# A change to a kernel

A Trainium2 kernel in raw Bass. Each change is traced through the code before it is run; then its result is given, and at the end why.

## The inputs

From the reference program:

~~~python
D_MODEL = 1024
BATCH = 1
SEQ = 512
DEPTH = 2
DEC_BATCH = 8
DEC_SEQ = 1
PAST_LEN = 256
PAGE_SIZE = 128
HEAD_DIM = 64
N_HEADS_A = D_MODEL // HEAD_DIM
N_HEADS_B = D_MODEL // HEAD_DIM
N_KV_B = N_HEADS_B // 4
DILATED = ((128, 1), (512, 4), (2048, 16))
N_DIL = len(DILATED)
BLOCK = 128
ROT_DIM = HEAD_DIM // 4
ROPE_THETA = 500000.0
N_GROUPS = 4
EXPERTS_PER_GROUP = 8
N_EXPERTS = N_GROUPS * EXPERTS_PER_GROUP
TOP_K = 2
D_EXPERT = D_MODEL // 4
N_A_LAYERS = DEPTH // 2
N_B_LAYERS = DEPTH - N_A_LAYERS
SB_BIAS_MIN = 2.0
SB_BIAS_MAX = 8.0
RMS_EPS = 1e-6
NEG_INF = -1e30
kernel_name = "yoco_stickbreak_dilated_hmoe_step"
~~~

The reference program's inputs, by name, type and shape:

~~~text
x_prompt: float32 [1, 512, 1024]
x_sample: float32 [8, 1, 1024]
cache_kv_a: float32 [1, 20, 128, 2, 16, 64]
cache_kv_b1: float32 [8, 128, 2, 4, 64]
cache_kv_b2: float32 [8, 256, 2, 4, 64]
cache_kv_b3: float32 [8, 256, 2, 4, 64]
page_table: int32 [8, 2]
g_attn: float32 [2, 1024]
g_ffn: float32 [2, 1024]
w_qkv_a: float32 [1, 1024, 3072]
w_o_a: float32 [1, 1024, 1024]
sb_bias: float32 [1, 16]
g_kv: float32 [1024]
w_kv_b: float32 [1024, 1536]
k_norm_b: float32 [3, 64]
w_q_b: float32 [1, 1024, 3072]
q_norm_b: float32 [1, 3, 64]
w_o_b: float32 [1, 1024, 1024]
w_router_group: float32 [2, 1024, 4]
b_router_group: float32 [2, 4]
w_router_expert: float32 [2, 1024, 32]
b_router_expert: float32 [2, 32]
w_gate: float32 [2, 32, 1024, 256]
w_up: float32 [2, 32, 1024, 256]
w_down: float32 [2, 32, 256, 1024]
~~~

## The kernel

This version passes the check below. Parts that the changes do not touch are left out, as marked.

~~~python
import math
from contextlib import ExitStack, contextmanager
import numpy as np
import concourse.bass as bass
from concourse import mybir
F32 = mybir.dt.float32
I32 = mybir.dt.int32
ALU = mybir.AluOpType
ACT = mybir.ActivationFunctionType
AX_X = mybir.AxisListType.X
ds = bass.ds
D = 1024
SEQ, DEC = 512, 8
TOK = SEQ + DEC
HALF = TOK // 2
TILES = [(t, 128) for t in range(SEQ // 128)] + [(SEQ // 128, DEC)]
NT = len(TILES)
KT = D // 128
HD = 64
NH = D // HD
NPAIR = NH // 2
PAST, PAGE = 256, 128
# ... lines 23 to 26 left out
NKV = NH // 4
NDIL = 3
KQ = 5 * HD
NG, NE, EPG = 4, 32, 8
FE = D // 4
CAP = 64
# ... lines 33 to 59 left out
    half = HD // 8
# ... lines 61 to 89 left out
        self.sem, self.total, self.n, self.base = sem, 0, 0, 0
# ... lines 91 to 105 left out
def flat(ap):
    return ap.rearrange("p a b -> p (a b)")
# ... lines 108 to 120 left out
def build(nc, a, outs):
# ... lines 122 to 130 left out
    with ExitStack() as ctx:
        def sb(name, shape, dt=F32, to=ctx):
            return to.enter_context(nc.sbuf_tensor(name, shape, dt))
        live, ended = [[]], []
        def sem(name):
            live[-1].append(nc.alloc_semaphore(name=name))
            return live[-1][-1]
# ... lines 138 to 146 left out
        ps = ctx.enter_context(nc.psum_tensor("ps", [128, 8 * 512], F32))
        def bank(b, n=1):
            return ps[:, 512 * b:512 * (b + n)]
        cst = sb("cst", [128, NFIRST])
        x = sb("x", [128, NT, D])
        oT = sb("oT", [128, NPAIR, TOK])
        def C(name):
            return cst[:, CONST[name][0]:CONST[name][1]]
        ident, ones = C("ident"), C("ones")
        s_act, s_dve, s_pool = sem("act_steps"), sem("dve_steps"), sem("pool_steps")
        act_do, dve_do, pool_do = Steps(s_act), Steps(s_dve), Steps(s_pool)
# ... lines 158 to 163 left out
        router = sb("router", [128, KT * (NG + NE) + NG + NE + KT])
        wr = router[:, 0:KT * (NG + NE)].rearrange("p (k n) -> p k n", k=KT)
        rb = router[:, KT * (NG + NE):(KT + 1) * (NG + NE)]
        r_gain = router[:, (KT + 1) * (NG + NE):]
        s_r, s_wr, s_ahead, s_copied = [], [], [], []
        SQUARED = (NT - 2, NT - 1)
        def router_of_layer(layer):
            s_r.append(sem(f"router_in{layer}"))
            s_wr.append(sem(f"router_scaled{layer}"))
            s_ahead.append(sem(f"x_turned_ahead{layer}"))
            s_copied.append(sem(f"x_copied_ahead{layer}"))
        def load_router(eng, layer):
            eng.dma_start(router[:, :], a["router"][layer]).then_inc(s_r[layer], 16)
        def scale_router(dve, layer):
            dve.wait_ge(s_r[layer], 16)
            nc.vector.tensor_tensor(wr[:, :, :], wr[:, :, :], r_gain.unsqueeze(2).to_broadcast([128, KT, NG + NE]),
                                    ALU.mult).then_inc(s_wr[layer], 1)
        def keep_busy(n, b):
# ... lines 182 to 190 stand in the diff
            for k in range(KT):
                last = nc.tensor.transpose(dst[:, k, 0:rows], x[0:rows, t, k:D:KT], ident[0:rows, 0:rows])
            return last
        class Norm:
# ... lines 195 to 204 left out
            def square(self, act, t, junk):
                rows = TILES[t][1]
                if t:
                    act.wait_ge(self.s_ms, t)
                elif self.k:
                    act.wait_ge(last_norm[0].s_rstd, NT)
                nc.scalar.activation(junk[0:rows, :], x[0:rows, t, :], ACT.Square, scale=D ** -0.5,
                                     accum_out=ss[0:rows, t:t + 1]).then_inc(self.s_ms, 1)
# ... lines 213 to 219 left out
        norm = first_norm = Norm([])
        class OutProjection:
# ... lines 222 to 240 left out
            def add(self, dve, turn, i, at=6):
# ... lines 242 to 244 left out
                nc.vector.tensor_tensor(xh, xh, bank(at + n)[0:TILES[t][1], :], ALU.add).then_inc(self.s_added, 1)
            def added(self, t):
                return self.total + 2 if t == NT - 1 else self.total - 2 * (NT - 1) + 2 * t + 2
        PIECE = 2 * D
# ... lines 249 to 285 left out
        UW = HD + KQ
# ... lines 287 to 316 left out
        xnT = sb("xnT_a", [128, KT, TOK], to=phA)
# ... lines 318 to 340 left out
        HK = KT // 2
# ... lines 342 to 349 left out
        with ExitStack() as ph, nc.Block() as block:
            qkvT = sb("qkvT", [128, 3, TOK], to=ph)
# ... lines 352 to 358 left out
            osum, junk = oh_a[:, 0, :], flat(qkvT)[:, 0:D]
# ... lines 360 to 362 left out
            ptf = sb("ptf", [128, 2, DEC * NCH], to=ph)
            zs = sb("zs", [128, NCH, DEC, NH], to=ph)
            spare = wA[:, 0].rearrange("p k n -> p (k n)")
            ws, sps = spare[:, 0:NCH * 128], spare[:, NCH * 128:2 * NCH * 128]
# ... lines 367 to 373 stand in the diff
            xn, idle, junk0 = vres[:, 12:14, :], vres[:, 14, 0:640], vres[:, 15, :]
            def rows_of_x(t):
                return a["x_prompt"][0, 128 * t:128 * t + 128, :] if t < 4 else a["x_sample"][:, 0, :]
            def turned_bank(t):
# ... lines 378 to 405 left out
            def _(sp):
                def load_x(t):
                    sp.dma_start(x[0:TILES[t][1], t, :], rows_of_x(t)).then_inc(s_x[t], 16)
# ... lines 409 to 411 left out
                sp.dma_start(cst[:, 0:128], a["const"][:, 0:128]).then_inc(s_ident, 16)
                sp.dma_start(gain_a[:, :], a["gain_cols_a"]).then_inc(s_ident, 16)
# ... lines 414 to 473 left out
            def _(pe):
                def turn_in(t):
                    rows = TILES[t][1]
                    pe.wait_ge(s_xn, t + 2)
                    if t >= 2:
                        pe.wait_ge(s_ev, t - 1)
                    for k in range(KT):
                        last = nc.tensor.transpose(turned_bank(t)[:, k, 0:rows], xn[0:rows, t % 2, k:D:KT], ident[0:rows, 0:rows])
                    last.then_inc(s_tp, 1)
                def project(m, n, halves=(0, 1)):
# ... lines 484 to 487 left out
                    for h in halves:
# ... lines 489 to 493 left out
                        if n == 0:
                            pe.wait_ge(s_ev, (2, 4)[h] if m == 0 else (3, NT)[h])
# ... lines 496 to 539 left out
                pe.wait_ge(s_xn, 1)
                for _ in range(5):
                    nc.tensor.matmul(bank(4), idle[:, 0:128], idle[:, 128:640], start=True, stop=True)
                pe.wait_ge(s_ident, 32)
# ... lines 544 to 563 left out
                for n in range(NPAIR):
# ... lines 565 to 586 left out
                    else:
# ... lines 588 to 602 left out
                        nc.tensor.matmul(tails[:, 128:256], C("tri"), sps[:, 128:256], start=True, stop=True,
                                         skip_group_check=True).then_inc(s_ct, 1)
# ... lines 605 to 655 left out
                for t in range(2):
                    pe.wait_ge(out_a.s_added, out_a.added(t))
                    turn_tile(t).then_inc(s_ahead[0], 1)
            @block.scalar
            def _(act):
                act_do.on(act)
                def proj_copy(m, n, h):
                    act.wait_ge(s_proj, in_plain(m, n, h))
                    half = SEQ // 2 if m == 0 else HALF
                    nc.scalar.activation(qkvT[:, m, half * h:half * h + half], bank(6 + h)[:, 0:half],
                                         ACT.Copy).then_inc(s_pev, 1)
# ... lines 667 to 674 left out
                def keep_first(n):
# ... lines 676 to 678 left out
                    nc.scalar.activation(first_p, bank(7)[:, 0:HALF], ACT.Copy).then_inc(s_ma, 1)
                def first_queries(n):
                    act.wait_ge(s_mp, NPROD * (n - 1) + 3)
                    nc.scalar.activation(qkvT[:, 0, 0:HALF], bank(7)[:, 0:HALF], ACT.Copy).then_inc(s_ma, 1)
                def key_copy(n):
                    act.wait_ge(s_kvo, 64 * n)
                    act.wait_ge(s_kvt, 2 * n + 1)
                    nc.scalar.activation(flat(kv_tok[:, 0, 0:4, :]), bank(6), ACT.Copy).then_inc(s_kve, 1)
                    nc.scalar.activation(kv_tok[0:DEC, 0, 4, :], ps[0:DEC, 1536 + NZ:1536 + NZ + 128], ACT.Copy).then_inc(s_kve, 1)
                for n in range(NPAIR):
# ... lines 689 to 703 left out
                    nc.scalar.activation(w[:, 0, :], ps[:, 0:NZ], ACT.Copy).then_inc(s_aev, 1)
# ... lines 705 to 711 left out
                for q in range(2):
                    act.wait_ge(s_pv, q + 1)
                    nc.scalar.activation(oh_a[:, q, 512:D], bank(3 * q + 1), ACT.Copy).then_inc(s_oha, 1)
                def square(t):
                    act.wait_ge(out_a.s_added, out_a.added(t))
                    norm.square(act, t, junk)
                square(0)
                act.wait_ge(s_op, 1)
                for q in range(2, 4):
                    nc.scalar.activation(osum[0:DEC, 256 * q:256 * q + 256], bank(0)[32 * q:32 * q + DEC, 0:256], ACT.Copy).then_inc(s_oa, 1)
# ... lines 722 to 726 left out
            def _(dve):
                dve_do.on(dve)
                nc.vector.memset(idle, 0.0).then_inc(s_xn, 1)
                def scaled(t):
                    rows = TILES[t][1]
                    dve.wait_ge(first_norm.s_rstd, t + 1)
                    if t >= 2:
                        dve.wait_ge(s_tp, t - 1)
                    nc.vector.tensor_scalar(xn[0:rows, t % 2, :], x[0:rows, t, :], rs[0:rows, t:t + 1], None, ALU.mult).then_inc(s_xn, 1)
                def copy_turned(t):
                    rows = TILES[t][1]
                    dve.wait_ge(s_tp, t + 1)
                    nc.vector.tensor_tensor(xnT[:, :, 128 * t:128 * t + rows], turned_bank(t)[:, :, 0:rows],
                                            gain_a[:, :].unsqueeze(2).to_broadcast([128, KT, rows]), ALU.mult).then_inc(s_ev, 1)
                scaled(0)
                scaled(1)
                dve.wait_ge(s_ident, 32)
# ... lines 744 to 762 left out
                def kv_copy(n, c):
# ... lines 764 to 766 left out
                    nc.vector.tensor_copy(flat(kv_tok[:, c, 0:4, :]), bank(6)).then_inc(s_kve, 1)
# ... lines 768 to 863 left out
                nc.vector.tensor_copy(oT[:, :, SEQ:TOK], bank(2)[:, 0:DEC * NPAIR].rearrange("p (n b) -> p n b", b=DEC)).then_inc(s_fin, 1)
# ... lines 865 to 877 left out
            def _(pool):
# ... lines 879 to 915 left out
                pool.wait_ge(s_ev, NT)
# ... lines 917 to 938 left out
                for t in range(NT - 2):
                    norm.power(pool, t)
# ... lines 941 to 948 left out
        def moe(layer, norm):
            L = str(layer)
            def lsem(n):
                return sem(f"{n}_{L}")
            over_i = sb("over_i" + L, [1, NOVER + 1], I32, to=phM)
# ... lines 954 to 960 stand in the diff
                more = sb("more" + L, [128, PIECE], to=ph)
                xn = [spare[:, w, :] for w in range(NT - 2)] + [ysb, more[:, 0:D]]
                scratch = sb("scratch" + L, [128, 2, PIECE], to=ph)
                extra = [flat(spare[:, 0:2]), flat(spare[:, 2:4]), flat(gain_rows), oT_flat[:, 0:2 * D], scratch[:, 0], scratch[:, 1]]
# ... lines 965 to 971 left out
                taken = [0, 0]
                def table(half, rows, *shape):
                    lo = taken[half]
                    taken[half] = lo + math.prod(shape)
                    assert taken[half] <= PIECE
                    dims = "abcd"[:len(shape)]
                    return scratch[0:rows, half, lo:taken[half]].rearrange(
                        f"p ({' '.join(dims)}) -> p {' '.join(dims)}", **dict(zip(dims, shape)))
# ... lines 980 to 985 left out
                lg = table(0, 128, NT, NG + NE)
                st = sb("st" + L, [128, 9, NT], to=ph)
                g4 = sb("g4" + L, [128, 3, NT, NG], to=ph)
                el = table(0, 128, NT, NE)
                oh, picked = sb("oh" + L, [128, 2, NT, NE], to=ph), table(1, 128, NT, NE)
                tmp = table(0, 128, NT, NE)
                rank = sb("rank" + L, [128, NT * NE], to=ph)
                own = table(1, 128, 2, NT * NE)
                place = sb("place" + L, [128, 2 * NT], to=ph)
# ... lines 995 to 1000 stand in the diff
                ovm = table(1, 1, NOVER, NE)
                ovf = sb("ovf" + L, [1, NOVER + 1], to=ph)
                oblk = table(1, 128, 2 * NT, NOVER)
                owho = table(1, 128, 2 * NT, 2, NOVER)
                otab = table(1, CAP, 2, NOVER)
# ... lines 1006 to 1011 left out
                at_last, sel, sel_far = [extra[PICKS - NHOME][:, 128 * NT * i:128 * NT * (i + 1)] for i in range(3)]
                at_last = at_last.rearrange("p (c s) -> p c s", s=CAP)
                sel, sel_far = [buf.rearrange("p (t q c) -> p t q c", t=NT, q=2) for buf in (sel, sel_far)]
                sel_turned = sel.rearrange("p t q c -> p (t q c)")[:, 0:TOK]
# ... lines 1016 to 1025 stand in the diff
                s_xt = lsem("xs_half_turned")
                s_xe = [lsem(f"xsT_half_ready{w}") for w in range(2)]
                s_gu = [lsem(f"gate_up_done{q}") for q in range(2)]
                s_si = [lsem(f"silu_ready{q}") for q in range(2)]
                s_h = [lsem(f"h_ready{q}") for q in range(2)]
                s_ht = [lsem(f"h_turned{q}") for q in range(2)]
                s_he = [lsem(f"hT_ready{q}") for q in range(2)]
                s_dn = [lsem(f"down_done{q}") for q in range(2)]
                s_ye = [lsem(f"y_half_copied{q}") for q in range(2)]
                s_yo = [lsem(f"y_stored{w}") for w in range(2)]
                o_in, o_dn, o_ye, o_yo, o_row, o_free = (
                    lsem("over_" + n) for n in ("in", "down", "copied", "stored", "rows", "y_free"))
                s_end, o_back, o_added = lsem("over_all_stored"), lsem("over_rows_back"), lsem("over_rows_added")
                s_sel, s_selt = lsem("picks_ready"), lsem("picks_turned")
                s_parked = lsem("x_samples_parked")
                ROUNDS = NE // 4
# ... lines 1042 to 1048 stand in the diff
                    last.then_inc(sig, 1)
                def copy_half(w, half):
                    return nc.scalar.activation(xsT[w][:, HALFK * half:HALFK * half + HALFK, :].rearrange("p k c -> p (k c)"),
                                                bank(2 + half), ACT.Copy)
                def gate_up(pe, gate, up, q, x, sig):
# ... lines 1054 to 1058 left out
                def turn_h(pe, q, sig, product=False):
                    for f in range(2):
                        out, cols = bank(6 + q)[:, CAP * f:CAP * f + CAP], h[:, q, f:FE:2]
                        if product:
                            last = nc.tensor.matmul(out, cols, ident[0:CAP, 0:CAP], start=True, stop=True)
                        else:
                            last = nc.tensor.transpose(out, cols, ident[0:CAP, 0:CAP])
# ... lines 1066 to 1108 left out
                def _(sp):
# ... lines 1110 to 1119 left out
                    for t, rows in TILES:
                        sp.wait_ge(s_xn, t + 1)
                        sp.dma_start(xn_rows[128 * t:128 * t + rows, :], xn[t][0:rows, :]).then_inc(s_st[0 if t < NT - 2 else NT - 2], 16)
# ... lines 1123 to 1127 left out
                    if layer == 0:
                        sp.wait_ge(s_cleared, 16 * (-(-2 * TOK // 128)))
                    if layer == 0:
                        load_extra(2)
                        load_more()
                        sp.wait_ge(s_l, NT)
# ... lines 1134 to 1164 left out
                    def add_far_rows():
                        sp.wait_ge(s_end, 1)
                        for i, (k, t) in enumerate([(k, t) for k in range(2) for t in range(NT)]):
                            r0, rows = TOK * k + 128 * t, TILES[t][1]
# ... lines 1169 to 1171 left out
                    with further_blocks(sp, lambda: all_down(sp), epilogue=add_far_rows) as (m, _):
                        e = sp.value_load(over_i[0:1, ds(m, 1)], min_val=0, max_val=NE - 1)
                        sp.wait_ge(o_dn, m + 1)
                        for k in range(3):
# ... lines 1176 to 1204 stand in the diff
                    for t in range(NT - 1):
                        later = NT - 1 - t
                        last = nc.tensor.matmul(ranks[:, NE * (t + 1):NE * NT].rearrange("p (u e) -> p u e", u=later), ones,
                                                picked[:, t, :].unsqueeze(1).to_broadcast([128, later, NE]),
                                                start=False, stop=(t == NT - 2), skip_group_check=True)
                    last.then_inc(s_rk, 1)
                    for t, rows in TILES:
                        last = nc.tensor.matmul(bank(5)[0:NE, 0:128], picked[0:rows, t, :], ones[0:rows, :], start=(t == 0), stop=(t == NT - 1))
                    last.then_inc(s_rk, 1)
                    def tables(out, picks, values, width, halves=0):
                        for n, (k, t) in enumerate([(k, t) for k in range(2) for t in range(NT)]):
                            if halves and t == 0:
                                pe.wait_ge(s_at, k + 1)
                            rows, c = TILES[t][1], NT * k + t
# ... lines 1219 to 1270 left out
                    with further_blocks(pe, over_tables) as (m, _):
                        pe.wait_ge(o_in, 48 * m + 48)
                        pe.wait_ge(s_xs[0], 16 * m + 16 * ROUNDS + 16)
                        for k in range(KT):
                            last = nc.tensor.matmul(bank(2)[:, CAP * k:CAP * k + CAP], xs[0:CAP, k:D:KT], ident[0:CAP, 0:CAP],
# ... lines 1276 to 1278 left out
                        gate_up(pe, gate_up_of([over_w[0]]), gate_up_of([over_w[1]]), 0, over_xT[:, :, 0:CAP], s_gu[0])
                        pe.wait_ge(s_h[0], m + NE // 2 + 1)
                        turn_h(pe, 0, s_ht[0], product=True)
                        pe.wait_ge(s_he[0], m + NE // 2 + 1)
                        pe.wait_ge(o_ye, 2 * m + 1)
# ... lines 1284 to 1300 stand in the diff
                    nc.scalar.activation(st[:, 6, :], st[:, 6, :], ACT.Exp).then_inc(s_gx, 1)
                    for half in range(2):
                        act.wait_ge(s_xt, half + 1)
                        copy_half(0, half).then_inc(s_xe[0], 1)
                    def experts(v, n, b, last_pair=False, stored=None):
# ... lines 1306 to 1312 left out
                        else:
                            act.wait_ge(s_selt, 3)
                            nc.scalar.activation(sel_T, sel_turned, ACT.Copy)
# ... lines 1316 to 1329 left out
                    nc.scalar.activation(sel_turned[:, 0:SEQ], bank(2), ACT.Copy).then_inc(s_selt, 1)
                    nc.scalar.activation(sel_turned[:, SEQ:TOK], bank(3)[:, 0:DEC], ACT.Copy).then_inc(s_selt, 1)
                    experts(NE // 2 - 1, ROUNDS - 1, 1, last_pair=True)
                    with further_blocks(act) as (m, _):
                        act.wait_ge(s_xt, m + NE + 1)
                        nc.scalar.activation(over_xT[:, :, 0:CAP], bank(2).rearrange("p (k c) -> p k c", k=KT),
                                             ACT.Copy).then_inc(s_xe[0], 1)
# ... lines 1337 to 1342 left out
                def _(dve):
                    dve_do.on(dve)
                    V = nc.vector
                    def first(p, dst, src, n, mx, ix, eq):
                        tiles = p.stop - p.start
                        shape = [128, tiles, n]
                        dve_do(V.tensor_reduce(st[:, mx, p], src, AX_X, ALU.max))
                        dve_do(V.tensor_tensor(eq, src, st[:, mx, p].unsqueeze(2).to_broadcast(shape), ALU.is_equal))
# ... lines 1351 to 1355 left out
                    def choose(p):
                        tiles = p.stop - p.start
                        ep = el[:, p, :]
                        first(p, g4[:, 0, p], lg[:, p, 0:NG], NG, 0, 1, g4[:, 1, p])
                        dve_do(V.tensor_scalar(g4[:, 1, p], g4[:, 0, p], -NEG, NEG, ALU.mult, ALU.add))
                        dve_do(V.tensor_tensor(ep.rearrange("p t (g e) -> p t g e", g=NG),
                                               lg[:, p, NG:].rearrange("p t (g e) -> p t g e", g=NG),
                                               g4[:, 1, p].unsqueeze(3).to_broadcast([128, tiles, NG, EPG]), ALU.add))
                        first(p, oh[:, 0, p], ep, NE, 2, 3, tmp[:, p, :])
# ... lines 1365 to 1370 stand in the diff
                        dve.wait_ge(norm.s_rstd, t + 1)
# ... lines 1372 to 1388 stand in the diff
                    dve.wait_ge(s_oh, 1)
                    for n, name in enumerate(("gid", "sid")):
                        ins = V.tensor_tensor(who[:, :, :, n, :].rearrange("p c q i -> p c i q"),
                                              oh[:, 0:2].rearrange("p k t (i q) -> p (k t) i q", q=2),
# ... lines 1393 to 1398 left out
                    for k in range(2):
                        c = slice(NT * k, NT * k + NT)
# ... lines 1401 to 1447 left out
                    over_do = Steps(lsem("over_steps"))
# ... lines 1449 to 1514 left out
                def _(pool):
# ... lines 1516 to 1518 left out
                    def gather(v):
                        if v >= 2:
                            pool.wait_ge(s_xt, 2 * v if v > 2 else 2)
                        pool.indirect_dma_start(out=(ysb if v == 1 else xs)[:, :], out_offset=None, in_=xn_rows, in_offset=rows_of(idx, 0, v),
                                                bounds_check=TOK - 1, oob_is_err=False).then_inc(s_xs[v % 2], 16)
                    def scatter(v):
                        for q in range(2):
                            pool.wait_ge(s_ye[q], 2 * v + 3)
                        pool.indirect_dma_start(out=y_rows, out_offset=rows_of(idx, 1, v), in_=ysb[:, :], in_offset=None,
                                                bounds_check=2 * TOK - 1, oob_is_err=False).then_inc(s_yo[v % 2], 16)
# ... lines 1529 to 1535 left out
                    pool.wait_ge(s_cleared, 16 * (-(-2 * TOK // 128)))
# ... lines 1537 to 1553 left out
                    with further_blocks(pool, over_rows_free, count) as (m, _):
# ... lines 1555 to 1558 left out
                        pool.indirect_dma_start(out=xs[0:CAP, :], out_offset=None, in_=xn_rows,
                                                in_offset=bass.IndirectOffsetOnAxis(ap=oidx[:, 0:1], axis=0),
                                                bounds_check=TOK - 1, oob_is_err=False).then_inc(s_xs[0], 16)
# ... lines 1562 to 1564 left out
                        pool.indirect_dma_start(out=y_rows, out_offset=bass.IndirectOffsetOnAxis(ap=oidx[:, 1:2], axis=0),
                                                in_=ysb[0:CAP, :], in_offset=None,
                                                bounds_check=2 * TOK - 1, oob_is_err=False).then_inc(o_yo, 16)
# ... lines 1568 to 1573 left out
            with ExitStack() as ph, nc.Block() as block:
                s_sum, s_act, s_pool, s_x, s_cb = (lsem(n) for n in ("last_pair_done", "act_copied", "y_second_added", "x_steps", "y_added"))
# ... lines 1576 to 1584 left out
                def _(sp):
# ... lines 1586 to 1590 left out
                    for n, cols in enumerate(HALVES):
                        sp.wait_ge(s_cb, END + 1 + n)
                        sp.dma_start(y_prompt[0, 128 * END:128 * END + 128, cols], x[:, END, cols]).then_inc(s_out, 16)
# ... lines 1594 to 1627 left out
                def _(act):
                    for i, t in enumerate(BY_PE):
                        nc.scalar.activation(far_share[:, i, :], ident, ACT.Copy, scale=wts[:, 1, t:t + 1]).then_inc(s_act, 1)
                    for k in range(2):
                        nc.scalar.activation(weigh[:, k, :], ident[0:DEC, 0:DEC], ACT.Copy, scale=wts[0:DEC, k, FEW:FEW + 1]).then_inc(s_act, 1)
                    for t in SHARED:
                        act.wait_ge(s_back[layer][t], 32)
                        nc.scalar.activation(far(t), far(t), ACT.Copy, scale=wts[:, 1, t:t + 1]).then_inc(s_act, 1)
                    act.wait_ge(s_sum, 4)
                    for q in range(4):
                        nc.scalar.activation(x[0:DEC, FEW, 256 * q:256 * q + 256], bank(0)[32 * q:32 * q + DEC, 0:256], ACT.Copy).then_inc(s_act, 1)
                @block.vector
                def _(dve):
# ... lines 1641 to 1667 left out
                    for cols in HALVES:
                        summed(END, 5, cols).then_inc(s_cb, 1)
        @scoped
        def layer_b(norm, next_norm):
            STEPS, STEP0 = (4, 2, 2), (0, 4, 6)
            NSTEP, NPART = sum(STEPS), 8
            UQ, UH, HK = UW // 4, UW // 2, KT // 2
# ... lines 1675 to 1685 left out
            late = sb("late_b", [128, DEC * 2 * NKV * HD], to=phB)
# ... lines 1687 to 1691 left out
            with ExitStack() as ph, nc.Block() as block:
# ... lines 1693 to 1735 left out
                PROD_BANK, TURN_BANK = (0, 2, 6, 4, 2), (4, 2, 6, 4, 2)
                s_lp = sem("b_last_pair_done")
                s_kvo = [sem(f"b_kv_stored{g}") for g in range(NDIL)]
                s_cb, s_xt, s_xc, s_gn, s_gain, s_xs, s_wm, s_ws, s_proj, s_ev, s_rope, s_kk = (
                    sem("b_" + n) for n in ("y_added", "x_turned", "xT_ready", "head_gains_in", "gain_ready",
# ... lines 1741 to 1745 left out
                s_tb, s_tbc, s_qk, s_sev, s_m0, s_mr, s_mo, s_mi, s_nr, s_nn, s_ex, s_tp, s_pta, s_ptd, s_pv, s_oc = (
# ... lines 1747 to 1756 left out
                def _(sp):
# ... lines 1758 to 1760 left out
                    def store_kv(j, g):
                        sp.wait_ge(s_rope, 3 * j + g + 1)
                        out_p, out_s, rows = kv_out[g]
                        for which, src in ((1, vo[:, j % 2, g]), (0, tok[:, g, 0:4, HD:2 * HD])):
                            dst = out_p[0, :, which, j, :]
                            if g:
                                sp.dma_start(dst.rearrange("(i r) e -> i r e", r=4), src).then_inc(s_kvo[g], 16)
                            else:
                                sp.dma_start(dst, src[:, 3, :]).then_inc(s_kvo[g], 16)
# ... lines 1770 to 1787 left out
                    def load_past(c, dst):
                        def rows(cache, step):
                            src = a[cache] if step == 1 else a[cache][:, 0:PAST:step]
# ... lines 1791 to 1826 left out
                def _(pe):
                    def turn_x(t, rows):
                        pe.wait_ge(s_xs, t + 1)
                        dst = bank(TURN_BANK[t], 2).rearrange("p (k m) -> p k m", k=KT)
                        for kt in range(KT):
                            last = nc.tensor.transpose(dst[:, kt, 0:rows], x_rows[t][0:rows, kt:D:KT], ident[0:rows, 0:rows])
                        last.then_inc(s_xt, 1)
                    def project(j, g, c, between=None):
# ... lines 1835 to 1842 left out
                        if i >= 2:
                            pe.wait_ge(s_ev, i - 1)
# ... lines 1845 to 1864 left out
                    def mixed_part(n, part):
# ... lines 1866 to 1873 left out
                        pe.wait_ge(s_ev, i - 1)
                        if part == 7:
                            last = sample_rows(i, g)
                        else:
                            tokens = (copies[0], mix_x[1], lower, mix_x[2], mix_x[0], None, mix_x[3])[part]
                            for c in range(2):
                                for k in range(HK):
                                    cols = (w[:, k, 0:UH], t2[:, k], w[:, HK + k, 0:UH], t3[:, k], t1[:, k],
# ... lines 1882 to 1886 left out
                                    last = nc.tensor.matmul(bank(i % 2)[:, UH * c:UH * c + UH], rows, cols,
                                                            start=(part in (0, 1, 4) and c == 0 and k == 0), stop=(part in (2, 5, 6) and c == 1 and k == HK - 1),
                                                            skip_group_check=True)
# ... lines 1890 to 1934 left out
                    def turn_p(j, i):
# ... lines 1936 to 1942 left out
                        for h in range(2):
# ... lines 1944 to 1946 left out
                            last.then_inc(s_tp, 1)
                    def weigh(j, i):
# ... lines 1949 to 1954 left out
                        for n, (g, b, lo, o) in enumerate(blocks):
                            cols = slice(b, SEQ, 4) if g else slice(128 * b, 128 * b + 128)
                            v = vo[:, j % 2, g, b if g or lo else b - 1, :]
                            for h in range(2):
                                last = nc.tensor.matmul(bank(2)[64 * h:64 * h + 64, cols], v, pT[:, q % 2, 512 * h + 128 * o:512 * h + 128 * o + 128],
                                                        start=(s == 0 and n == 0), stop=(s == 3 and n == len(blocks) - 1),
                                                        skip_group_check=True)
# ... lines 1962 to 1991 left out
                    for j in range(NKV):
# ... lines 1993 to 1996 left out
                        def ahead(u, c):
# ... lines 1998 to 2002 left out
                            elif (u, c) in GIVEN:
                                i = GIVEN[u, c]
                                if i == 0:
                                    pe.wait_ge(s_ev, chunk0[-1])
# ... lines 2007 to 2073 left out
                def _(act):
# ... lines 2075 to 2087 left out
                    def scale_tokens(t):
# ... lines 2089 to 2093 left out
                        act.wait_ge(norm.s_rstd, t + 1)
                        nc.scalar.activation(x_rows[t][0:rows, :], x[0:rows, t, :], ACT.Copy, scale=rs[0:rows, t:t + 1]).then_inc(s_xs, 1)
                    def copy_turned(t):
                        rows = TILES[t][1]
                        act.wait_ge(s_xt, t + 1)
                        src = bank(TURN_BANK[t], 2).rearrange("p (k m) -> p k m", k=KT)
# ... lines 2100 to 2115 left out
                    def turned(j, g):
# ... lines 2117 to 2167 left out
                def _(dve):
# ... lines 2169 to 2185 left out
                    def evict(j, g, c):
                        n = 3 * j + g
                        if mixed(n):
                            for part in PARTS[c]:
                                evict_mixed(j, g, part)
                            return
                        i = chunk0[n] + c
                        dve.wait_ge(s_proj, i + 1)
                        if c == 0:
                            room(j, g)
                        if c < 4:
                            V.tensor_copy(tok[:, g, c, HD:], bank(i % 2)[:, HD:UW])
                            V.tensor_copy(vo[:, j % 2, g, c, :], bank(i % 2)[:, 0:HD]).then_inc(s_ev, 1)
                        else:
                            evict_samples(g, i)
# ... lines 2201 to 2211 left out
                    def evict_mixed(j, g, part):
# ... lines 2213 to 2215 left out
                        early, late = tok[:, g, 0:2, UH:UW], tok[:, g, 2:4, UH:UW]
# ... lines 2217 to 2471 left out
            SLOTS, QROWS = 128 + S1ROWS, NDIL * DEC
            with ExitStack() as ph, nc.Block() as block:
# ... lines 2474 to 2506 left out
                def _(pe):
# ... lines 2508 to 2536 left out
                    for q in range(2):
                        for g, lo, hi in ((0, 0, 128),) + tuple((g, 128 + lo, 128 + hi) for g, lo, hi in ranges):
                            for m in range(2):
                                for i in range(4):
                                    last = nc.tensor.matmul(scores_of(q)[32 * i:32 * i + 32, lo:hi], qm[:, m, DEC * g + 4 * q + i, :],
                                                            keysT[:, 4 * q + i, m, lo:hi], start=(m == 0), stop=(m == 1),
                                                            skip_group_check=True)
# ... lines 2544 to 2585 left out
                def _(dve):
# ... lines 2587 to 2598 left out
                    turned = bank(4)[:, 0:8 * QROWS].rearrange("p (m i r) -> p m r i", m=2, i=4)
# ... lines 2600 to 2636 left out
                def _(act):
# ... lines 2638 to 2640 left out
                    def square(t):
                        act.wait_ge(out_b.s_added, out_b.added(t))
                        next_norm.square(act, t, junk)
# ... lines 2644 to 2700 left out
~~~

## The check

Each version is built for the chip and then run in the instruction-level simulator with its race detector on. The run must end, and the outputs must be finite and agree with the reference within bounds. A version can fail by a data race, a semaphore race, a deadlock, NaN or inf, wrong values, a read of memory that it has not written, or a refusal by the build. The simulator fills memory that was never written with NaN and refuses most reads of bytes that still belong to an earlier tile.

## Change 1, to the kernel above

~~~diff
--- before.py
+++ after.py
@@ -182,9 +182,11 @@
             for _ in range(n):
                 nc.tensor.matmul(bank(b), ident, cst[:, 0:512], start=True, stop=True)
         router_of_layer(0)
+        x_turned = flat(oT)[:, 0:KT * SEQ].rearrange("p (k m) -> p k m", k=KT)
+        samples_turned = flat(oT)[:, KT * SEQ:KT * TOK].rearrange("p (k m) -> p k m", k=KT)
         def copy_ahead(act, layer):
             act.wait_ge(s_ahead[layer], 1)
-            nc.scalar.activation(flat(oT)[:, 0:D], bank(0, 2), ACT.Copy).then_inc(s_copied[layer], 1)
+            nc.scalar.activation(x_turned[:, :, 0:128], bank(0, 2).rearrange("p (k m) -> p k m", k=KT), ACT.Copy).then_inc(s_copied[layer], 1)
         def turn_tile(t):
             rows = TILES[t][1]
             dst = bank(2 * (t % 2), 2).rearrange("p (k m) -> p k m", k=KT)
@@ -367,7 +369,7 @@
             ws32 = spare[:, 2 * NCH * 128:2 * NCH * 128 + NCH * DEC * 32].rearrange("p (c b h) -> p c b h", c=NCH, b=DEC)
             norm = Norm([a["g_ffn"][0]])
             s_idx = sem("row_index_ready")
-            s_ident, s_xn, s_tp, s_ev = sem("ident_and_gain_in"), sem("idle_and_xn_ready"), sem("x_turned"), sem("xnT_ready")
+            s_ident, s_xn, s_tp, s_ev = sem("ident_and_gain_in"), sem("idle_and_xn_ready"), sem("x_turned"), sem("x_and_partial_logits_copied")
             first_sems = [s_ident, s_xn, s_tp, s_ev, s_tables, s_wq]
             for first in first_sems:
                 live[-1].remove(first)
@@ -954,7 +956,6 @@
             early = (NHOME, EARLY_B)[layer]
             with ExitStack() as ph, nc.Block() as block:
                 oT_flat = flat(oT)
-                xnT = [oT_flat[:, D * w:D * w + D].rearrange("p (k m) -> p k m", k=KT) for w in range(2)]
                 xsT = [oT_flat[:, D * (2 + w):D * (3 + w)].rearrange("p (k c) -> p k c", k=KT) for w in range(2)]
                 xs, ysb = (sb(n + L, [2 * CAP, D], to=ph) for n in ("xs", "ysb"))
                 spare = sb("spare" + L, [128, 4, D], to=ph)
@@ -995,6 +996,8 @@
                 at = table(0, 128, 2 * NT, CAP)
                 who = table(0, 128, 2 * NT, 2, 2, NE // 2)
                 idx = sb("idx" + L, [128, 2, NE // 2], I32, to=ph)
+                fold = table(0, 128, NG + NE)
+                partial = scratch[:, 1, taken[1]:taken[1] + TOK]
                 nov = table(1, NE, 2, 128)
                 ovb = sb("ovb" + L, [128, NE + 1], to=ph)
                 far = table(0, 128, NE)
@@ -1016,10 +1019,10 @@
                 kept = sb("kept" + L, [128, 2, 2, NT], to=ph)
                 share = sb("share" + L, [128, 2, NT, 2], to=ph)
                 s_xn, s_tp, s_ev, s_l, s_ex, s_gx, s_oh, s_rk, s_at, s_tab, s_idx, s_nv, s_ob, s_over = (
-                    lsem(n) for n in ("xn_ready", "xn_turned", "xnT_ready", "logits_done", "exp_in",
+                    lsem(n) for n in ("xn_ready", "x_turned_and_routed", "x_and_partial_logits_copied", "logits_done", "exp_in",
                                       "exp_ready", "onehot_ready", "ranks_done", "places_ready", "tables_done", "rows_known",
                                       "over_counted", "over_base", "over_known"))
-                s_lb = lsem("logits_ready")
+                s_lb = lsem("fold_and_logits_ready")
                 s_mark = lsem("xs_and_mark_cleared")
                 s_st = {t: lsem(f"xn_stored_from{t}") for t in (0, NT - 2)}
                 s_xs = [lsem(f"xs_in{w}") for w in range(2)]
@@ -1042,7 +1045,7 @@
                 PIECES = 3 * NE
                 HALFK = KT // 2
                 def logits(t, rows):
-                    return bank(4 + t % 4)[0:rows, 0:NG + NE]
+                    return bank(7)[0:rows, (NG + NE) * t:(NG + NE) * (t + 1)]
                 def turn_half(pe, rows, half, sig):
                     for i in range(HALFK):
                         last = nc.tensor.transpose(bank(2 + half)[:, 128 * i:128 * i + 128], rows[:, HALFK * half + i:D:KT], ident)
@@ -1176,29 +1179,42 @@
                             sp.dma_start(over_w[k], weight_rows(layer, e, k)).then_inc(o_in, 16)
                 @block.tensor
                 def _(pe):
-                    def turn_x(t):
-                        if t == 2:
-                            pe.wait_ge(s_copied[layer], 1)
-                        else:
-                            pe.wait_ge(s_ev, t - 2)
-                        turn_tile(t).then_inc(s_tp, 1)
-                    def router(t, rows):
-                        if t == 0:
-                            pe.wait_ge(s_wr[layer], 1)
-                            pe.wait_ge(s_copied[layer], 1)
-                        else:
-                            pe.wait_ge(s_ev, t)
-                        if t >= 4:
-                            pe.wait_ge(s_lb, t - 3)
+                    def turn_samples():
+                        rows = TILES[NT - 1][1]
                         for k in range(KT):
-                            last = nc.tensor.matmul(logits(t, rows), xnT[t % 2][:, k, 0:rows],
-                                                    wr[:, k, :], start=(k == 0), stop=(k == KT - 1))
-                        last.then_inc(s_l, 1)
-                    for t in range(NT):
-                        router(*TILES[t])
-                        if t + 2 < NT:
-                            turn_x(t + 2)
-                    keep_busy(4, 0)
+                            last = nc.tensor.transpose(bank(6)[:, rows * k:rows * k + rows], x[0:rows, NT - 1, k:D:KT], ident[0:rows, 0:rows])
+                        last.then_inc(s_tp, 1)
+                    def route(out, turned):
+                        half = KT // 2
+                        for k in range(half):
+                            for c in range(2):
+                                last = nc.tensor.matmul(out[64 * c:64 * c + 64], router[:, (NG + NE) * (half * c + k):(NG + NE) * (half * c + k) + 64],
+                                                        turned[:, half * c + k, :], start=(k == 0), stop=(k == half - 1), skip_group_check=True)
+                        last.then_inc(s_tp, 1)
+                    def fold_tile(t, rows):
+                        nc.tensor.matmul(logits(t, rows), partial[:, 128 * t:128 * t + rows], fold, start=True, stop=True,
+                                         skip_group_check=True).then_inc(s_l, 1)
+                    pe.wait_ge(s_copied[layer], 1)
+                    turn_tile(2).then_inc(s_tp, 1)
+                    pe.wait_ge(s_ev, 1)
+                    turn_tile(3).then_inc(s_tp, 1)
+                    turn_samples()
+                    pe.wait_ge(s_wr[layer], 1)
+                    route(bank(4)[:, 0:256], x_turned[:, :, 0:256])
+                    pe.wait_ge(s_ev, 3)
+                    route(bank(5)[:, 0:256], x_turned[:, :, 256:512])
+                    pe.wait_ge(s_lb, 1)
+                    pe.wait_ge(s_ev, 5)
+                    for t in range(2):
+                        fold_tile(*TILES[t])
+                    pe.wait_ge(s_ev, 4)
+                    route(bank(0)[:, 0:DEC], samples_turned)
+                    pe.wait_ge(s_ev, 6)
+                    for t in range(2, 4):
+                        fold_tile(*TILES[t])
+                    pe.wait_ge(s_ev, 7)
+                    fold_tile(*TILES[NT - 1])
+                    keep_busy(6, 0)
                     pe.wait_ge(s_oh, 1)
                     ranks = bank(6)
                     nc.tensor.matmul(ranks[:, 0:NT * NE], C("strict"), flat(picked), start=True, stop=False, skip_group_check=True)
@@ -1284,17 +1300,26 @@
                         down(pe, down_of([over_w[2]]), 0, o_dn)
                 @block.scalar
                 def _(act):
-                    for t, rows in TILES[1:]:
-                        if t < 2:
-                            act.wait_ge(s_ahead[layer], t + 1)
-                        else:
-                            act.wait_ge(s_tp, t - 1)
-                            act.wait_ge(s_l, t - 1)
-                        src = bank(2 * (t % 2), 2).rearrange("p (k m) -> p k m", k=KT)
-                        nc.scalar.activation(xnT[t % 2][:, :, 0:rows], src[:, :, 0:rows], ACT.Copy).then_inc(s_ev, 1)
-                        if t == 1:
-                            for late in range(SQUARED[layer], NT):
-                                norm.square(act, late, xn[late])
+                    def copy_tile(t):
+                        nc.scalar.activation(x_turned[:, :, 128 * t:128 * t + 128], bank(2 * (t % 2), 2).rearrange("p (k m) -> p k m", k=KT),
+                                             ACT.Copy).then_inc(s_ev, 1)
+                    def copy_partial(n, cols, src):
+                        act.wait_ge(s_tp, 3 + n)
+                        nc.scalar.activation(partial[:, cols], src, ACT.Copy).then_inc(s_ev, 1)
+                    act.wait_ge(s_ahead[layer], 2)
+                    copy_tile(1)
+                    if SQUARED[layer] == NT - 2:
+                        norm.square(act, NT - 2, xn[NT - 2])
+                    act.wait_ge(s_tp, 1)
+                    copy_tile(2)
+                    act.wait_ge(s_tp, 2)
+                    copy_tile(3)
+                    norm.square(act, NT - 1, xn[NT - 1])
+                    act.wait_ge(s_tp, 3)
+                    nc.scalar.activation(flat(oT)[:, KT * SEQ:KT * TOK], bank(6)[:, 0:KT * DEC], ACT.Copy).then_inc(s_ev, 1)
+                    copy_partial(1, slice(0, 256), bank(4)[:, 0:256])
+                    copy_partial(2, slice(256, 512), bank(5)[:, 0:256])
+                    copy_partial(3, slice(SEQ, TOK), bank(0)[:, 0:DEC])
                     act.wait_ge(s_ex, 1)
                     nc.scalar.activation(g4[:, 2], g4[:, 2], ACT.Exp).then_inc(s_gx, 1)
                     act.wait_ge(s_ex, 2)
@@ -1365,6 +1390,7 @@
                         dve_do(V.scalar_tensor_tensor(out=ep, in0=oh[:, 0, p], scalar=3 * NEG, in1=ep, op0=ALU.mult, op1=ALU.add))
                         first(p, oh[:, 1, p], ep, NE, 4, 5, tmp[:, p, :])
                         return V.tensor_tensor(picked[:, p], oh[:, 0, p], oh[:, 1, p], ALU.add)
+                    V.tensor_tensor(fold, ident[:, 0:NG + NE], ident[:, 64:64 + NG + NE], ALU.add).then_inc(s_lb, 1)
                     dve_do(V.memset(lg[:, NT - 1, :], 0.0))
                     dve.wait_ge(norm.s_g, 16)
                     for t, rows in TILES:
@@ -1372,17 +1398,14 @@
                         V.scalar_tensor_tensor(out=xn[t][0:rows, :], in0=x[0:rows, t, :], scalar=rs[0:rows, t:t + 1],
                                                in1=norm.gb[0][0:rows, :], op0=ALU.mult, op1=ALU.mult).then_inc(s_xn, 1)
                     def evict(tiles):
+                        dve.wait_ge(s_l, tiles.stop)
                         for t in tiles:
                             rows = TILES[t][1]
-                            dve.wait_ge(s_l, t + 1)
                             V.scalar_tensor_tensor(out=lg[0:rows, t, :], in0=logits(t, rows), scalar=rs[0:rows, t:t + 1], in1=rb[0:rows, :],
                                                    op0=ALU.mult, op1=ALU.add).then_inc(s_lb, 1)
-                        dve.wait_ge(s_lb, tiles.stop)
-                    FIRST = NT - 3
-                    evict(range(0, FIRST))
-                    dve_do(choose(slice(0, FIRST)))
-                    evict(range(FIRST, NT))
-                    choose(slice(FIRST, NT)).then_inc(s_oh, 1)
+                        dve.wait_ge(s_lb, tiles.stop + 1)
+                    evict(range(NT))
+                    choose(slice(0, NT)).then_inc(s_oh, 1)
                     V.tensor_tensor(g4[:, 2], lg[:, :, 0:NG], st[:, 0, :].unsqueeze(2).to_broadcast([128, NT, NG]),
                                     ALU.subtract).then_inc(s_ex, 1)
                     V.tensor_tensor(st[:, 6, :], st[:, 4, :], st[:, 2, :], ALU.subtract).then_inc(s_ex, 1)
~~~

### Trace

**Step 1. Hunks.**
- H1: `x_turned` views `oT` columns 0..4095 as 8 × 512, and `samples_turned` views columns 4096..4159 as 8 × 8. `copy_ahead` now writes columns 512k..512k+127 for each k.
- H2, H5: semaphore labels only.
- H3: `xnT` is removed; `xsT` stays on `oT` columns 2048..4095.
- H4: `fold` (36 columns) joins scratch half 0; `partial` (520 columns) is an unreserved slice of half 1.
- H6: `logits` moves from banks 4..7 to bank 7, columns 36t..36t+35.
- H7: PE routes with router weights stationary into banks 4, 5 and 0, folds into bank 7, and turns samples into bank 6; `s_tp`, `s_ev`, `s_l` and `s_lb` are recounted.
- H8: ACT makes three more `x_turned` copies (`s_ev`), then three partial copies.
- H9, H10: DVE builds `fold` (`s_lb` 1), waits for all logits, and chooses over all five tiles.

**Step 2. Does `copy_ahead` overwrite `oT` while the out projection reads it?** The old write covered columns 0..1023, head pairs 0 and 1. The new one reaches column 3584+127 = 3711, so it crosses into pair 7, which starts at 3640. It waits on `s_ahead[layer] >= 1`, which `turn_tile(0)` raises. In the first layer, `turn_tile(t).then_inc(s_ahead[0], 1)` is the last statement of the PE body, after every out-projection matmul. The Trainium skill's TensorE page states that matmuls start and complete in program order, so those reads of `oT` are over. The tail of the layer-B PE body is left out.

**Step 3. Size and layout of the views.** `oT` has 8·520 = 4160 columns, and the views need 4096+64 = 4160. The sample transposes write `bank(6)[:, rows * k:rows * k + rows]`, so k = 7 ends at column 64. ACT copies those 64 columns flat, and `samples_turned` reads them as k·8+m. The order matches, and feature selection `k:D:KT` agrees with `turn_tile`.

**Step 4. The stationary slice is 64 wide over 36-wide blocks: in bounds, and written?** `router` has 288+36+8 = 332 columns. The last block, k = 7, reads 252..315: wr up to 287, then 28 columns of `rb`. The load fills the whole tile, and `s_wr` follows `s_r`. Output rows 36..63 and 100..127 therefore hold finite unwanted products.

**Step 5. Does folding discard them?** `fold[p, n]` is 1 for p = n or p = 64+n, with n below 36, and 0 elsewhere. Unwanted rows meet zeros, and finite times zero adds nothing. `partial[:, 128t:128t+rows]` is K=128 by M=rows, so the result is [rows, 36] and equals the c = 0 sum (k 0..3) plus the c = 1 sum (k 4..7). That is the old contraction split in two. The two halves write partitions 0..63 and 64..127 of each bank, so `partial` is written on all 128 partitions.

**Step 6. Accumulation bits.** In `route`, k = 0 has `start` for c = 0 and for c = 1. The PSUM page of the Trainium skill makes the cleared region bank × written quadrants. Quadrants 0,1 and 2,3 are disjoint, so c = 1 does not clear c = 0's bits. In bank 7, each fold is a single starting matmul. A later fold clears bits but not data, so tiles 0..3 survive until DVE reads them.

**Step 7. Counts by hand.**
- `s_tp`: tile 2 gives 1, tile 3 gives 2, samples 3, routes 4, 5, 6. `copy_partial(n)` waits 3+n = 4, 5, 6. Correct.
- `s_ev`: tile 1 gives 1, tile 2 gives 2, tile 3 gives 3, samples 4, partials 5, 6, 7.
- PE: the route to bank 4 reads tile 0 (`s_copied`) and tile 1 (`s_ev` 1). The route to bank 5 waits 3. Folds 0,1 wait 5; folds 2,3 wait 6; the sample route waits 4; the last fold waits 7. Each matches its producer.
- `s_lb`: `fold` makes it 1, and five evictions make it 6 = `tiles.stop + 1`. Nothing else can make it 1, because evictions wait `s_l` 5.

**Step 8. Is there a cycle?** ACT needs `s_ahead` 2 from the earlier block. PE needs `s_ev` 1 before tile 3, and ACT gives that before waiting `s_tp` 1. PE's `s_lb` wait is met by DVE's first printed instruction in that part, ahead of the norm waits. The squares retain their tile order: layer 0 does 3 then 4, layer 1 only 4. `s_tp` 2, ahead of square 4, does not depend on the norm. No cycle shows.

**Step 9. PSUM reuse.**
- Banks 0,1: `turn_tile(2)` after `s_copied`. The sample route into bank 0 follows `s_ev` 5, so the copy of tile 2 is done. `keep_busy(6, 0)` comes after `s_ev` 7, the copy that reads bank 0.
- Banks 2,3: tile 3 is turned only after `s_ev` 1.
- Bank 6: ranks wait `s_oh`, downstream of `s_ev` 4.
- Bank 7: DVE waits `s_l` 5 before its first read, so no fold runs beside it.
- Bank 4 is read by ACT while PE writes bank 5 or 7: different banks.

Banks 6 and 7 were used by the earlier out projection's adds, in a preceding block. The new early sample transpose also needs the final x. The removed `turn_x(4)` carried no add wait either, and that alone proves little; the ordering rests on `nc.Block` ending before this one begins, whose mechanism is not printed.

**Step 10. Scratch space.** Half 0 as printed: lg 180, el 160, tmp 160, at 640, who 640, fold 36, far 32 = 1848 of 2048. Left-out lines may add tables, so the assertion cannot be totalled. `partial` begins after picked 160 and own 320, at 480 if nothing is hidden, and ends at 1000. It overlays `nov` and probably the over tables. Those hold overflow counts derived after choosing; choosing follows `s_l` 5, hence the last read of `partial`. `picked` lies below it. An early clear of those tables is not printed.

**Step 11. Who overwrites `x_turned`?** `xsT` is written by ACT after `s_xt`, later than its partial copies and, through the picks, later than every route. SP's layer-0 load beyond `sp.wait_ge(s_l, NT)` still sees five `s_l` increments; the last follows all routes on PE. Left-out waits on the recounted `s_lb`, `s_ev` or `s_tp` cannot be checked.

**Step 12. DVE tail.** `evict(range(NT))` reads `rs` after the loop's `s_rstd` waits up to 5. Rows 8..127 of the last `lg` tile are zero from the memset. `choose(slice(0, NT))` uses five-tile shapes that fit `st`, `g4`, `oh` and `tmp`, and `picked` is complete at `s_oh`. `fold`'s two inputs both start at partition 0.

**Step 13. Weighing.** No printed line gives a fault. The riskiest new access is `copy_ahead`'s wide write into `oT`; the `s_ahead` increment at the end of the PE body closes it. Remaining doubt lies in the unseen layer-B tail, hidden tables in half 0, and unseen waits on recounted semaphores. The forecast is that the version will pass.

Verdict before the run: it passes the check (chance of passing: 82 in 100).

### Result

The version passed the check.

## Why change 1 passed

A near version failed with a data race:

~~~text
PsumBankConflict: PSUM bank conflict (core 0): Activation READ(ps) and the earlier PE WRITE(ps) both use PSUM bank 4, partitions 0-31, and nothing orders them: the earlier instruction is PE instruction #1051 and engine Activation is only synchronized with PE instructions through #1044.
Prior Instruction I-2725 :  PE Matmult out=[dt.float32@ps_set+2304:[[4096, 64], [1, 256]]] in=[dt.float32@oT_set+1792:[[4160, 128], [1, 256]], dt.float32@router_set+108:[[332, 128], [1, 64]]] start_tensor_calc=False stop_tensor_calc=True tile_size=(128, 64) tile_position=(0, 0) 
[cut]
~~~

From that version to this one:

~~~diff
--- before.py
+++ after.py
@@ -1203,5 +1203,5 @@
                     route(bank(4)[:, 0:256], x_turned[:, :, 0:256])
                     pe.wait_ge(s_ev, 3)
-                    route(bank(4)[:, 256:512], x_turned[:, :, 256:512])
+                    route(bank(5)[:, 0:256], x_turned[:, :, 256:512])
                     pe.wait_ge(s_lb, 1)
                     pe.wait_ge(s_ev, 5)
@@ -1209,5 +1209,5 @@
                         fold_tile(*TILES[t])
                     pe.wait_ge(s_ev, 4)
-                    route(bank(5)[:, 0:DEC], samples_turned)
+                    route(bank(0)[:, 0:DEC], samples_turned)
                     pe.wait_ge(s_ev, 6)
                     for t in range(2, 4):
@@ -1319,6 +1319,6 @@
                     nc.scalar.activation(flat(oT)[:, KT * SEQ:KT * TOK], bank(6)[:, 0:KT * DEC], ACT.Copy).then_inc(s_ev, 1)
                     copy_partial(1, slice(0, 256), bank(4)[:, 0:256])
-                    copy_partial(2, slice(256, 512), bank(4)[:, 256:512])
-                    copy_partial(3, slice(SEQ, TOK), bank(5)[:, 0:DEC])
+                    copy_partial(2, slice(256, 512), bank(5)[:, 0:256])
+                    copy_partial(3, slice(SEQ, TOK), bank(0)[:, 0:DEC])
                     act.wait_ge(s_ex, 1)
                     nc.scalar.activation(g4[:, 2], g4[:, 2], ACT.Exp).then_inc(s_gx, 1)
@@ -1399,7 +1399,7 @@
                                                in1=norm.gb[0][0:rows, :], op0=ALU.mult, op1=ALU.mult).then_inc(s_xn, 1)
                     def evict(tiles):
+                        dve.wait_ge(s_l, tiles.stop)
                         for t in tiles:
                             rows = TILES[t][1]
-                            dve.wait_ge(s_l, t + 1)
                             V.scalar_tensor_tensor(out=lg[0:rows, t, :], in0=logits(t, rows), scalar=rs[0:rows, t:t + 1], in1=rb[0:rows, :],
                                                    op0=ALU.mult, op1=ALU.add).then_inc(s_lb, 1)
~~~

The easiest place to break is a reader and PE meeting in one PSUM bank. After the first route raises `s_tp` to 4, ACT runs `copy_partial(1, slice(0, 256), bank(4)[:, 0:256])` while PE, needing only `s_ev` 3, starts the second route. Here that route writes `bank(5)[:, 0:256]`.

The near version wrote `bank(4)[:, 256:512]`. Its message shows this: the write at offset 2304 is 4·512+256, and #1051 is the seventh of eight matmuls (k = 3, c = 0) if #1044 ends the first route. The ACT read is therefore likely `copy_partial(1)`. The columns are disjoint, but the Trainium skill's PSUM page counts by bank × quadrant and the message names bank 4, partitions 0-31, so the two agree.

With bank 5 now being read by `copy_partial(2)`, the sample route goes to `bank(0)[:, 0:DEC]`. `pe.wait_ge(s_ev, 5)` stands before it, so the copy of tile 2 has left banks 0 and 1. In bank 7, `dve.wait_ge(s_l, tiles.stop)` holds DVE until all five folds are done. The old `dve.wait_ge(s_l, t + 1)` would let it read tile 0 beside a later fold (not run alone).

On a chip. No chip run of this version is shown, and a pass in the simulator leaves that open.

The trace in hindsight. The forecast was right. Step 9 decided it: bank 4 against bank 5, and bank 7 behind `s_l` 5. One statement there is false: "Bank 4 is read by ACT while PE writes bank 5 or 7". Folds wait `s_ev` 5, which the bank-4 copy itself raises, so during that read PE can write bank 5 only. Step 9 also leaves out the bank-5 read, beside which PE writes bank 7 and bank 0; both differ from 5. Step 13 ranks the `oT` write above the bank split that the near version failed on. Steps 2, 10 and 11 leaned on left-out lines, and step 9 on the block's unprinted ordering; the simulator run settles those doubts for the simulator only, apart from the table sizes, whose `assert taken[half] <= PIECE` already passed in the build.

To carry over. When a change splits PSUM results into pieces that another engine copies out while TensorE goes on, check that the piece being read and the piece being written lie in different banks; disjoint columns of one bank and quadrant still conflict.
